# A change to a kernel

A Trainium2 kernel in raw Bass. Each change is traced through the code before it is run; then its result is given, and at the end why.

## The inputs

From the reference program:

~~~python
D_MODEL = 1024
BATCH = 1
SEQ = 512
DEPTH = 1
D_MIX = D_MODEL
GDN_HEADS = 4
GDN_DK = 128
GDN_DV = 128
GDN_QK = GDN_HEADS * GDN_DK
GDN_V = GDN_HEADS * GDN_DV
GDN_CONV = 4
GDN_CHUNK = 64
CF_CH = D_MIX - GDN_V
CF_KERNEL = 31
N_EXPERTS = 32
TOP_K = 4
D_FF = D_MODEL
SWIGLU_LIMIT = 7.0
SWIGLU_ALPHA = 1.702
MOE_BLOCK = 128
NORM_EPS = 1e-6
OFF_Q = 0
OFF_K = OFF_Q + GDN_QK
OFF_V = OFF_K + GDN_QK
OFF_Z = OFF_V + GDN_V
OFF_B = OFF_Z + GDN_V
OFF_A = OFF_B + GDN_HEADS
OFF_CF = OFF_A + GDN_HEADS
IN_COLS = OFF_CF + 2 * CF_CH
kernel_name = "hybrid_gdn_conformer_moe_block"
_drawn_inputs = setup_inputs
def setup_inputs(seed: int = 0) -> dict:
    key = jax.random.key(seed)
    ks = jax.random.split(key, 20)
    f32 = jnp.float32
    nrm = lambda k, shape, sc: jax.random.normal(k, shape, f32) * sc
    return {
        "x": jax.random.normal(ks[0], (BATCH, SEQ, D_MODEL), f32),
        "attn_norm_w": 1.0 + nrm(ks[1], (DEPTH, D_MODEL), 0.02),
        "w_in": nrm(ks[2], (DEPTH, D_MODEL, IN_COLS), D_MODEL ** -0.5),
        "gdn_conv_w": nrm(ks[3], (DEPTH, GDN_CONV, 2 * GDN_QK + GDN_V), GDN_CONV ** -0.5),
        "gdn_a_log": jnp.log(jax.random.uniform(ks[4], (DEPTH, GDN_HEADS), f32, 1.0, 16.0)),
        "gdn_dt_bias": nrm(ks[5], (DEPTH, GDN_HEADS), 0.1),
        "gdn_norm_w": 1.0 + nrm(ks[6], (DEPTH, GDN_DV), 0.02),
        "cf_dw_w": nrm(ks[7], (DEPTH, CF_KERNEL, CF_CH), CF_KERNEL ** -0.5),
        "cf_dw_b": nrm(ks[8], (DEPTH, CF_CH), 0.02),
        "cf_ln_w": 1.0 + nrm(ks[9], (DEPTH, CF_CH), 0.02),
        "cf_ln_b": nrm(ks[10], (DEPTH, CF_CH), 0.02),
        "w_out": nrm(ks[11], (DEPTH, D_MIX, D_MODEL), D_MIX ** -0.5),
        "ffn_norm_w": 1.0 + nrm(ks[12], (DEPTH, D_MODEL), 0.02),
        "w_router": nrm(ks[13], (DEPTH, D_MODEL, N_EXPERTS), D_MODEL ** -0.5),
        "b_router": nrm(ks[14], (DEPTH, N_EXPERTS), 0.01),
        "w_gate_up": nrm(ks[15], (DEPTH, N_EXPERTS, D_MODEL, 2 * D_FF), D_MODEL ** -0.5),
        "b_gate_up": nrm(ks[16], (DEPTH, N_EXPERTS, 2 * D_FF), 0.02),
        "w_down": nrm(ks[17], (DEPTH, N_EXPERTS, D_FF, D_MODEL), D_FF ** -0.5),
        "b_down": nrm(ks[18], (DEPTH, N_EXPERTS, D_MODEL), 0.02),
        "final_norm_w": 1.0 + nrm(ks[19], (D_MODEL,), 0.02),
    }
def setup_inputs(seed=0):
    import zlib
    import numpy as np
    out = dict(_drawn_inputs(seed))
    spreads = {}
    factors = {'gdn_dt_bias': 4.383, 'b_gate_up': 5.714, 'b_down': 6.606, 'final_norm_w': 2.831}
    for name, (base, spread) in spreads.items():
        noise = np.random.default_rng([zlib.crc32(name.encode()), seed]).standard_normal(out[name].shape)
        drawn = base * np.exp(spread * noise) if base else spread * noise
        out[name] = __import__('jax').numpy.asarray(drawn.astype(out[name].dtype))
    for name, factor in factors.items():
        out[name] = (out[name] * factor).astype(out[name].dtype)
    return out
~~~

## The kernel

This version passes the check below. Parts that the changes do not touch are left out, as marked.

~~~python
from contextlib import ExitStack
import concourse.bass as bass
from concourse import mybir
F32 = mybir.dt.float32
I32 = mybir.dt.int32
BF16 = mybir.dt.bfloat16
ALU = mybir.AluOpType
ACT = mybir.ActivationFunctionType
AX_X = mybir.AxisListType.X
P = 128
CHUNK = 64
TOP_K = 4
# ... lines 13 to 15 left out
GROUP = 32
GROUPS = 4
CAP = GROUP * GROUPS
STAGES = 4
def block_kernel(nc, x, attn_norm_w, w_in, gdn_conv_w, gdn_a_log, gdn_dt_bias, gdn_norm_w, cf_dw_w, cf_dw_b,
                 cf_ln_w, cf_ln_b, w_out, ffn_norm_w, w_router, b_router, w_gate_up, b_gate_up, w_down,
                 b_down, final_norm_w, out):
    _, SEQ, D = x.shape
    H = gdn_a_log.shape[1]
    DK = gdn_norm_w.shape[1]
    QK = H * DK
    CF = cf_dw_w.shape[2]
    TAPS = cf_dw_w.shape[1]
    CONV = gdn_conv_w.shape[1]
    E = w_router.shape[2]
    T = SEQ // P
    KC = D // P
    CT = CF // P
# ... lines 34 to 36 left out
    PAD = TAPS - 1
# ... lines 38 to 40 left out
    SLOT = 2 * D
# ... lines 42 to 50 left out
    with ExitStack() as ctx:
        def sb(name, cols, dt=F32):
            return ctx.enter_context(nc.sbuf_tensor(name, [P, cols], dt))
        def sem(name):
            return ctx.enter_context(nc.semaphore(name))
        ring = sb("ring", 8 * SLOT)
        dslots = sb("dslots", 4 * SLOT)
# ... lines 58 to 60 left out
        qkbuf = sb("qkbuf", 2 * 2 * SEQ)
        vbuf = sb("vbuf", SEQ)
        intra = sb("intra", H * SEQ)
# ... lines 64 to 68 left out
        consts = sb("consts", 17 * P)
# ... lines 70 to 79 left out
        def view(t, start, *dims):
            n = 1
            for d in dims:
                n *= d
            v = t[:, start:start + n]
            names = "abcd"[:len(dims)]
            if len(dims) > 1:
                v = v.rearrange(f"p ({' '.join(names)}) -> p {' '.join(names)}",
                                **{names[i]: dims[i] for i in range(1, len(dims))})
            return v
# ... lines 90 to 96 left out
        ubuf = view(dslots, 0, CT, SEQ + PAD)
        o0 = CT * (SEQ + PAD)
        cacc = view(dslots, o0, CT, SEQ)
# ... lines 100 to 107 stand in the diff
        lmasksc = view(dslots, o0 + 2 * CHUNK, 5, CHUNK)
        assert o0 + 9 * CHUNK <= 4 * SLOT
        xn = view(convbuf, 0, 2, D)
        thbuf = convbuf[:, 2 * (SEQ + CONV - 1):]
        o0 = 2 * D
# ... lines 113 to 120 left out
        zr = view(zrows, 0, T, QK)
# ... lines 122 to 125 left out
        (ident, ones, triu, blk, half0, half1, strict, trif) = (consts[:, i * P:(i + 1) * P] for i in range(8))
# ... lines 127 to 129 left out
        epst = consts[:, 14 * P:14 * P + 1]
        zero1 = consts[:, 14 * P + 1:14 * P + 2]
        one1 = consts[:, 14 * P + 2:14 * P + 3]
        iota_e = consts[:, 14 * P + 32:14 * P + 64]
        thr = consts[:, 14 * P + 64:14 * P + 64 + ROUNDS_MAX - 1]
# ... lines 135 to 140 stand in the diff
            for d in dims:
# ... lines 142 to 145 left out
        PT = take(CT, 52)
# ... lines 147 to 165 left out
        Gm = view(kbg, 0, T, E)
# ... lines 167 to 170 left out
        S = view(sqbuf, 0, H, P)
        vn = view(sqbuf, SEQ, H, P)
# ... lines 173 to 184 stand in the diff
        xT = view(wq, CAP * 8, GROUPS, KC * GROUP)
# ... lines 186 to 198 left out
        bank = [ctx.enter_context(nc.psum_tensor(f"bank{i}", [P, 512], F32)) for i in range(8)]
# ... lines 200 to 206 left out
        param_in, gate_in, bias_in, late_in, wr_in = (sem(n) for n in
# ... lines 208 to 213 left out
        act_self, dve_self, pool_self = sem("act_self"), sem("dve_self"), sem("pool_self")
# ... lines 215 to 221 left out
        cnt_read = sem("cnt_read")
        ab_dve, ab_act, ga_ready, fold_ready = sem("ab_dve"), sem("ab_act"), sem("ga_ready"), sem("fold_ready")
        proj_done, proj_act, proj_dve = (sem(n) for n in ("proj_done", "proj_act", "proj_dve"))
# ... lines 225 to 230 left out
        a_ready, in_ready, kv_ready, qd_ready = (sem(n) for n in ("a_ready", "in_ready", "kv_ready", "qd_ready"))
        p_done, p_ready, xx_done, xx_ready = (sem(n) for n in ("p_done", "p_ready", "xx_done", "xx_ready"))
        uw_done, uw_ready = sem("uw_done"), sem("uw_ready")
        cacc_ready, mean_done, xc_ready, csq_ready, var_done, crs_ready, cy_ready, cth_ready, cmix_ready = (
            sem(n) for n in ("cacc_ready", "mean_done", "xc_ready", "csq_ready", "var_done", "crs_ready",
                             "cy_ready", "cth_ready", "cmix_ready"))
        ws_done, vn_ready, su_done, s_ready, o_done, o_copied = (sem(n) for n in (
            "ws_done", "vn_ready", "su_done", "s_ready", "o_done", "o_copied"))
        osq_ready, oss_ready, ors_ready, mix_ready, mix_turned, mixT_ready = (sem(n) for n in (
# ... lines 240 to 245 left out
        gm_ready, tg_ready, xnT_half = sem("gm_ready"), sem("tg_ready"), sem("xnT_half")
        gt_done, gt_copied, bd_done, acc_ready = (sem(n) for n in ("gt_done", "gt_copied", "bd_done", "acc_ready"))
        hot_ready, idx_done, idx_ready, gathered, xt_ready = (sem(n) for n in (
            "hot_ready", "idx_done", "idx_ready", "gathered", "xt_ready"))
        gu_used, hid_ready, g2_ready, sg_ready, act_ready = (sem(n) for n in (
            "gu_used", "hid_ready", "g2_ready", "sg_ready", "act_ready"))
        d_used, y_ready, scattered, y_last = sem("d_used"), sem("y_ready"), sem("scattered"), sem("y_last")
        d_last = sem("d_last")
        g2_last, sg_last, act_last = sem("g2_last"), sem("sg_last"), sem("act_last")
# ... lines 255 to 260 stand in the diff
            def mark(self, ins):
                ins.then_inc(self.s, 1)
                self.n += 1
            def settle(self):
                self.eng.wait_ge(self.s, self.n)
# ... lines 266 to 270 left out
        Z0 = Q0 + 3 * H
# ... lines 272 to 292 left out
        def unit_ap(u):
            return view(ring, (u % 8) * SLOT, KC, 256) if u < NU - 2 else view(ring, (u % 8) * SLOT, 4, 512)
        def tokens_left(engine, i):
            return engine.value_load(left[0:1, bass.ds(i, 1)], min_val=0, max_val=SEQ)
# ... lines 297 to 305 stand in the diff
            sp.dma_start(xr[:, 0, :], x2d[0:P, :]).then_inc(x_in[0], 16)
            for i, v in enumerate((cf_dw_b, cf_ln_w, cf_ln_b)):
                sp.dma_start(prow[TAPS + i:TAPS + i + 1, :], v).then_inc(param_in, 16)
# ... lines 309 to 328 left out
            def gate_up(i, c):
                sp.dma_start(view(ring, c * SLOT, SLOT), rows_of(i % E, c)).then_inc(slot_in[c], 16)
# ... lines 331 to 395 left out
        def _(pool):
# ... lines 397 to 472 left out
            for s in range(Q0, NT + 1):
                h, steps = gdn_of(s)
                if 0 in steps:
                    mask_decays(h)
# ... lines 477 to 486 stand in the diff
                    pool.wait_ge(oss_ready, t)
                nc.gpsimd.tensor_tensor(osq, osb[t % 2], osb[t % 2], ALU.mult).then_inc(osq_ready, 1)
# ... lines 489 to 586 left out
            tokens = tokens_left(pool, m + 1)
# ... lines 588 to 602 left out
        def _(act):
            own = Own(act, act_self)
            A = nc.scalar.activation
            act.preload_act_table_set("natural_log_exp_and_others")
            act.dma_start(prow[0:TAPS, :], cf_dw_w[0]).then_inc(param_in, 16)
# ... lines 608 to 613 stand in the diff
                own.mark(A(zrows[:, (t % 2) * D:(t % 2) * D + D], xr[:, t, :], ACT.Square,
# ... lines 615 to 618 left out
                A(rstdx[:, t:t + 1], rstdx[:, t:t + 1], ACT.Exp, scale=-0.5).then_inc(rstdx_ready, 1)
            act.dma_start(bgu_rows, b_gate_up[0]).then_inc(bias_in, 16)
# ... lines 621 to 696 left out
            def gdn(h, k):
# ... lines 698 to 706 left out
                if k == 3:
# ... lines 708 to 714 left out
                    ins.then_inc(kv_ready, 1)
                if k == GDN_STEPS - 1:
                    act.wait_ge(uw_done, h + 1)
                    A(uval[:, h, :, :], view(bank[3], 0, T, P), ACT.Copy).then_inc(uw_ready, 1)
# ... lines 719 to 724 stand in the diff
                    gdn(h, 0)
# ... lines 726 to 728 left out
                if s >= 2:
# ... lines 730 to 750 stand in the diff
                act.wait_ge(o_done, n + 1)
                if t >= 2:
                    act.wait_ge(mix_turned, t - 1)
                A(osb[t % 2][b:b + CHUNK, :, :], view(bank[3 + n % 2], 0, H, P)[ob:ob + CHUNK, :, :],
                  ACT.Copy).then_inc(o_copied, 1)
            def o_rstd(t):
                act.wait_ge(oss_ready, t + 1)
                if t >= 1:
                    act.wait_ge(mix_ready, t)
                own.mark(A(rsl, rso, ACT.Ln, bias=epst, scale=1.0 / DK))
                own.settle()
                A(rsl, rsl, ACT.Exp, scale=-0.5).then_inc(ors_ready, 1)
            def mixT_copy(t):
# ... lines 764 to 770 stand in the diff
                own.settle()
            def x2_rstd(t):
                own.mark(A(rstd2[:, t:t + 1], ss2[:, t:t + 1], ACT.Ln, bias=epst, scale=1.0 / D))
                own.settle()
                A(rstd2[:, t:t + 1], rstd2[:, t:t + 1], ACT.Exp, scale=-0.5).then_inc(rstd2_ready, 1)
# ... lines 776 to 783 left out
            def lgT_copy(t):
# ... lines 785 to 787 left out
                A(lgT, bank[5][:, 0:P], ACT.Copy).then_inc(lgT_copied, 1)
            def top_exp(t):
                act.wait_ge(mx_ready, t + 1)
# ... lines 791 to 815 stand in the diff
            xnT_copy(0)
# ... lines 817 to 830 left out
            xnT_copy(3)
# ... lines 832 to 839 stand in the diff
                gates = slot_gate.rearrange("p s g -> p (s g)")
                for g in range(GROUPS):
                    ins = A(yb[:, g, :], bank[4 + g // 2][:, (g % 2) * QD:(g % 2 + 1) * QD], ACT.Copy,
                            scale=gates[:, bass.ds(stage * GROUPS + g, 1)])
                ins.then_inc(y_ready, 1)
            def sigmoid_gate(visit):
                act.wait_ge(g2_ready, visit)
                A(sg, g2, ACT.Sigmoid, scale=ALPHA).then_inc(sg_ready, 1)
            act.sem_inc(y_ready, 1)
            sigmoid_gate(1)
            with act.Fori(1, m + 1) as i:
                sigmoid_gate(i + 1)
# ... lines 852 to 857 stand in the diff
            for g in range(GROUPS):
                act.wait_ge(g2_last, g + 1)
                A(sg[:, g, :], g2[:, g, :], ACT.Sigmoid, scale=ALPHA).then_inc(sg_last, 1)
            for g in range(GROUPS):
                act.wait_ge(d_last, g + 1)
                A(y_end[:, g, :], bank[g][:, 0:QD], ACT.Copy,
                  scale=slot_gate[:, (E - 1) % STAGES, g:g + 1]).then_inc(y_last, 1)
            act.dma_start(finw, final_norm_w.rearrange("(o d) -> o d", o=1).to_broadcast([P, D])).then_inc(
# ... lines 866 to 877 left out
        def _(dve):
# ... lines 879 to 930 left out
            def taps(n, j_max):
                for _ in range(n):
                    j, k = divmod(tap_at[0], TAPS)
                    if j > j_max or j >= CT:
                        return
                    if k == 0:
                        dve.wait_ge(proj_dve, j + 1)
                        own.mark(V.tensor_scalar(cacc[:, j, :], ubuf[:, j, 0:SEQ], PT[:, j, 0:1],
                                                 PT[:, j, TAPS:TAPS + 1], ALU.mult, ALU.add))
                    else:
                        own.settle()
                        own.mark(V.scalar_tensor_tensor(out=cacc[:, j, :], in0=ubuf[:, j, k:k + SEQ],
                                                        scalar=PT[:, j, k:k + 1], in1=cacc[:, j, :],
                                                        op0=ALU.mult, op1=ALU.add))
                    tap_at[0] += 1
                    if k == TAPS - 1:
                        own.settle()
                        dve.sem_inc(cacc_ready, 1)
# ... lines 949 to 977 left out
            def norm(s):
                kind, h, b = TILES[s]
                if kind != "qkv" or b == 2:
                    return
                dst = (qT[h % 2], kT[h % 2])[b]
                dve.wait_ge(rs_ready, 2 * h + b + 1)
                V.scalar_tensor_tensor(out=dst, in0=dst, scalar=0.5 * (DK ** -0.5 if b == 0 else 1.0),
                                       in1=sq[b], op0=ALU.mult, op1=ALU.mult).then_inc(norm_ready, 1)
# ... lines 986 to 995 left out
            def gdn(h, k):
# ... lines 997 to 1019 left out
                if k == 2:
# ... lines 1021 to 1030 left out
                    V.scalar_tensor_tensor(out=X, in0=X, scalar=-1.0, in1=bcm(identc), op0=ALU.mult,
                                           op1=ALU.add).then_inc(xx_ready, 1)
                    dve.wait_ge(xx_ready, XX_STEPS * h + 1)
                    V.transpose(XT[:, :, :], X[:, :, :]).then_inc(xx_ready, 1)
                if 5 <= k < 15:
                    s = LEVELS[1 + (k - 5) // 2]
                    if k % 2 == 1:
# ... lines 1038 to 1044 stand in the diff
                h, steps = gdn_of(s)
# ... lines 1046 to 1048 left out
                jobs = []
                tap = lambda n: (lambda: taps(n, CT - 1 if s >= Q0 else (s - 2) // 2))
                if p >= 0:
                    jobs += [tap(2) if p >= Z0 else lambda: conv4(p), lambda: None, lambda: silu(p)]
# ... lines 1053 to 1126 stand in the diff
                pair = PAIRS[t % 2]
# ... lines 1128 to 1166 left out
            def gates_of(t):
                dve.wait_ge(ex_ready, 2 * t + 2)
                own.mark(V.reciprocal(sums[:, 1:2], sums[:, 0:1]))
                own.settle()
# ... lines 1171 to 1194 stand in the diff
            tgv = view(tg, 0, T * E, 6)
# ... lines 1196 to 1292 left out
            def add_bias(t):
                dve.wait_ge(bd_done, t + 1)
                V.tensor_tensor(x2[:, t, 0:HALF], BIAS_PAIR[0][:, :], x2[:, t, 0:HALF], ALU.add)
                V.tensor_tensor(x2[:, t, HALF:D], BIAS_PAIR[1][:, :], x2[:, t, HALF:D], ALU.add
                                ).then_inc(acc_ready, 1)
            dve.wait_ge(first_in, 32)
# ... lines 1299 to 1314 stand in the diff
            dve.sem_inc(hid_ready, GROUPS)
# ... lines 1316 to 1327 left out
            def act_part(e, visit, base):
# ... lines 1329 to 1331 left out
                def biased(out, half):
                    bias = bgu[:, half * KC:(half + 1) * KC, bass.ds(e, 1)]
                    bias = bias.rearrange("p b o -> p (b o)").rearrange("p (b o) -> p b o", o=1)
# ... lines 1335 to 1371 left out
            def last_act():
# ... lines 1373 to 1385 left out
                def biased(out, g, half):
                    bias = bgu[:, half * KC:(half + 1) * KC, E - 1:E].to_broadcast([P, KC, GROUP])
# ... lines 1388 to 1399 left out
                def product(g):
# ... lines 1401 to 1403 left out
                    V.scalar_tensor_tensor(out=actT[:, g, :], in0=u2[:, g, :], scalar=1.0, in1=g2[:, g, :],
                                           op0=ALU.add, op1=ALU.mult).then_inc(act_last, 1)
                turn_at = {0: turn(0)}
                for g in range(GROUPS):
                    limits(g)
# ... lines 1409 to 1414 stand in the diff
            dve.wait_ge(acc_ready, T)
            for k in range(TOP_K - 1):
                dve.wait_ge(plane_in[k], 16)
                for t in range(T):
                    if k >= 1:
                        dve.wait_ge(added, (k - 1) * T + t + 1)
                    V.tensor_tensor(fin[:, t, :], fin[:, t, :], PLANES[k][:, t, :], ALU.add).then_inc(added, 1)
# ... lines 1422 to 1436 left out
        def _(pe):
# ... lines 1438 to 1467 left out
            def gates(k):
# ... lines 1469 to 1475 left out
                else:
# ... lines 1477 to 1479 left out
                    M(bank[4][:, 64:64 + TH], triu, g, start=True, stop=True)
                    M(bank[4][:, 96:96 + TH], blk, g, start=True, stop=True)
                    M(bank[4][:, 128:128 + TH], half0, g, start=True, stop=True)
# ... lines 1483 to 1489 stand in the diff
                if kind == "cf":
                    pe.wait_ge(proj_dve, a + 1)
                elif kind == "qkv":
                    pe.wait_ge(proj_act, CT + 3 * a + b + 1)
                else:
                    pe.wait_ge(proj_dve, CT + a + 1)
# ... lines 1496 to 1526 left out
            def gdn(h, k):
# ... lines 1528 to 1579 left out
                if k == 15:
                    pe.wait_ge(xx_ready, XX_STEPS * h + XX_STEPS)
                    pe.wait_ge(kv_ready, h + 1)
# ... lines 1583 to 1586 left out
                    for t, f in TF:
                        r = slice(f * CHUNK, (f + 1) * CHUNK)
                        ins = M(bank[4 + 2 * f][:, t * CHUNK:(t + 1) * CHUNK], kbgv[r, t, :], XT[r, t, :],
# ... lines 1590 to 1595 stand in the diff
                for c in range(KC):
# ... lines 1597 to 1599 left out
                    if s == 2 and c == 1:
# ... lines 1601 to 1623 stand in the diff
                    pe.wait_ge(o_copied, n - 1)
                for h in range(H):
                    ins = M(bank[3 + n % 2][:, h * P:(h + 1) * P], wqT[:, h, n, :], S[:, h, :],
                            start=(h == 0), stop=False, skip_group_check=True)
                ins.then_inc(ws_done, 1)
            def su(n):
                t, f = divmod(n, 2)
                b = CHUNK * f
                ob = CHUNK - b
                if n == 0:
                    pe.wait_ge(uw_ready, 3 * H)
                    pe.wait_ge(qd_ready, H)
                    new = uval[:, :, 0, :]
                else:
                    pe.wait_ge(vn_ready, n)
                    new = vn
                for h in range(H):
                    ins = M(bank[5][:, h * P:(h + 1) * P], ktail[b:b + CHUNK, h, t, :], new[b:b + CHUNK, h, :],
                            start=True, stop=True)
                ins.then_inc(su_done, 1)
                for h in range(H):
                    ins = M(bank[3 + n % 2][ob:ob + CHUNK, h * P:(h + 1) * P],
                            intraT[b:b + CHUNK, h, t, :], new[b:b + CHUNK, h, :],
                            start=(n == 0 and h == 0), stop=True, skip_group_check=True)
                ins.then_inc(o_done, 1)
# ... lines 1649 to 1655 left out
            def outp(t, k0, k1):
                pair = PAIRS[t % 2]
                for k in range(k0, k1):
                    kc, half = divmod(k, 2)
                    c = (kc + H) % KC
                    if k == 0 and t >= 2:
                        pe.wait_ge(x2_ready, t - 1)
# ... lines 1663 to 1668 stand in the diff
                        pe.wait_ge(mixT_ready, t + 1)
                    lhs = mixT[t % 2][:, c, :] if c < H else cacc[:, c - H, t * P:(t + 1) * P]
                    w = view(ring, (4 + c // 2) * SLOT, 2, D)[:, c % 2, half * HALF:(half + 1) * HALF]
                    ins = M(pair[half][:, :], lhs, w, start=(kc == 0), stop=(kc == KC - 1))
                if k1 == 16:
                    ins.then_inc(op_done, 1)
# ... lines 1675 to 1699 left out
            def logits_turn(t):
                pe.wait_ge(lgT_copied, t + 1)
                if t == 0:
                    pe.wait_ge(mixT_ready, T)
                else:
# ... lines 1705 to 1735 stand in the diff
            outp(2, 8, 16)
# ... lines 1737 to 1765 left out
            def idx_mm(e, hot_wait):
# ... lines 1767 to 1771 left out
                                start=(t == 0), stop=(t == T - 1))
# ... lines 1773 to 1782 stand in the diff
                    pe.wait_ge(gt_copied, 1)
                if t >= 1:
                    pe.wait_ge(acc_ready, t)
                for half in range(2):
# ... lines 1787 to 1793 stand in the diff
            def gu_mm(c, g, first=False):
                w = view(ring, c * SLOT, 2, D)
# ... lines 1796 to 1802 left out
            def gate_up(i, first=False, pairs=range(0, KC, 2), known=None):
                tokens = tokens_left(pe, i) if known is None else known
                for c0 in pairs:
                    if first and c0 in EARLY:
                        pe.wait_ge(early_in, 32)
                    else:
                        landed_before = 32 if c0 in EARLY else 48
                        pe.wait_ge(slot_in[c0], i * 16 + landed_before)
                        pe.wait_ge(slot_in[c0 + 1], i * 16 + landed_before)
                    by_bank = c0 == 0
                    if by_bank:
                        if not first:
                            pe.wait_ge(hid_ready, i * GROUPS + 1)
                        for c in (c0, c0 + 1):
                            gu_mm(c, 0, first)
                    with pe.If(tokens > 2 * GROUP):
                        if by_bank and first:
                            pe.wait_ge(xt_ready, 2)
                        elif by_bank:
                            pe.wait_ge(hid_ready, i * GROUPS + 2)
                        for c in (c0, c0 + 1):
                            gu_mm(c, 2, first)
                        with pe.If(tokens > 3 * GROUP):
                            if by_bank and not first:
                                pe.wait_ge(hid_ready, i * GROUPS + 3)
                            for c in (c0, c0 + 1):
                                gu_mm(c, 3, first)
                    if by_bank and not first:
                        pe.wait_ge(hid_ready, i * GROUPS + GROUPS)
                    for c in (c0, c0 + 1):
                        for g in (1,) if by_bank else range(2):
                            ins = gu_mm(c, g, first)
                        ins.then_inc(gu_used, 1)
# ... lines 1836 to 1843 stand in the diff
                    if known is None and c0 == 4:
                        pe.wait_ge(idx_ready, i + 2)
                        idx_mm((i + 2) % E, (i + 3) * (T + 1) - 1)
# ... lines 1847 to 1866 left out
                    down_mm(u, 1).then_inc(d_used, 1)
# ... lines 1868 to 1874 stand in the diff
                pe.wait_ge(act_ready, i)
                pe.wait_ge(y_ready, i)
                tokens = tokens_left(pe, i - 1)
# ... lines 1878 to 1888 stand in the diff
                    c = 2 * u + cc
# ... lines 1890 to 1932 left out
~~~

## The check

Each version is built for the chip and then run in the instruction-level simulator with its race detector on. The run must end, and the outputs must be finite and agree with the reference within bounds. A version can fail by a data race, a semaphore race, a deadlock, NaN or inf, wrong values, a read of memory that it has not written, or a refusal by the build. The simulator fills memory that was never written with NaN and refuses most reads of bytes that still belong to an earlier tile. The race detector takes semaphore waits and drains, with what follows from them, as order. Queue order serves between TensorE's matmuls and transposes, except in the row-tile case below; on another engine it does not order a compute instruction's write after an earlier compute instruction's read, whatever the distance. It also counts as data races, when nothing orders them, two engines on one PSUM bank and 32-partition quadrant, reads included; two matmuls from different row tiles of one tiling mode into one bank and quadrant; and two Pool instructions in which different Q7 cores both read or both write the same 16 partitions, the cores being counted from each operand's start partition. A wait on an engine's compute instruction covers its earlier compute instructions. Most reads of SBUF or PSUM bytes last written under another tensor's name are refused, padding included.

## Change 1, to the kernel above

~~~diff
--- before.py
+++ after.py
@@ -100,8 +100,8 @@
         o0 += CT * SEQ
         HS = T * CHUNK
         Am, X, XT, Pm, DT, Dm = (view(dslots, o0 + i * HS, T, CHUNK) for i in range(6))
-        assert o0 + 5 * SEQ + P <= 3 * SLOT + SLOT // 2
-        o0 = 3 * SLOT + SLOT // 2
+        assert o0 + 6 * SEQ <= 4 * SLOT - 9 * CHUNK
+        o0 = 4 * SLOT - 9 * CHUNK
         identc, lmask1c, lmask2c, lmask4c, lmask8c, lmask16c, lmask32c, strictc, triuc = (
             dslots[:, o0 + i * CHUNK:o0 + (i + 1) * CHUNK] for i in range(9))
         lmaskc = {2: lmask2c, 4: lmask4c, 8: lmask8c, 16: lmask16c, 32: lmask32c}
@@ -135,6 +135,8 @@
         past = consts[:, 15 * P + 4:15 * P + 5]
         tokp = consts[:, 15 * P + 5:15 * P + 6]
         rank0 = consts[:, 15 * P + 8:15 * P + 8 + T]
+        normcol = consts[:, 15 * P + 16:15 * P + 17]
+        normhalf = consts[:, 15 * P + 17:15 * P + 18]
         off = [0]
         def take(*dims):
             n = 1
@@ -173,12 +175,12 @@
         osb = [view(dslots, CT * (SEQ + PAD) + CT * SEQ + i * SEQ, H, P) for i in range(2)]
         osq = view(dslots, CT * (SEQ + PAD) + CT * SEQ + 2 * SEQ, H, P)
         mixT = [view(dslots, CT * (SEQ + PAD) + CT * SEQ + (3 + i) * SEQ, H, P) for i in range(2)]
-        normrow = view(dslots, CT * (SEQ + PAD) + CT * SEQ + 5 * SEQ, P)
+        csum = dslots[:, 4 * SLOT - 9 * CHUNK - SEQ:4 * SLOT - 9 * CHUNK - SEQ + SEQ]
         router = take(KC, E)
         assert off[0] <= 2048, off[0]
         lgT = vbuf[:, 0:P]
         GT = vbuf[0:E, :]
-        bdn = intra[0:E, 0:D]
+        bdn = qkbuf[0:E, 0:D]
         ab_sb = thbuf[:, 0:SEQ]
         prow = qkbuf[0:52, 0:CF]
         xg = view(wq, 0, GROUPS, QD)
@@ -255,6 +257,7 @@
         fss_ready, fin_ready, pool_step, landed = (sem(n) for n in ("fss_ready", "fin_ready", "pool_step",
                                                                     "landed"))
         router_ready, rows_known = sem("router_ready"), sem("rows_known")
+        norm_halved, csum_ready = sem("norm_halved"), sem("csum_ready")
         class Own:
             def __init__(self, eng, s):
                 self.eng, self.s, self.n = eng, s, 0
@@ -297,9 +300,11 @@
         def visits_less_two(engine):
             return engine.value_load(n_iter[0:1, 0:1], min_val=E - 2, max_val=E * ROUNDS_MAX - 2)
         def bank_of(s):
-            return bank[s % 3]
+            return bank[s % 3] if s < Z0 else bank[(s - Z0) % 2]
+        MEAN_BANK = bank[2]
+        MEAN_AT, VAR_AT = Z0, Z0 + 1
         PAIRS = [(bank[0], bank[1]), (bank[2], bank[7])]
-        BIAS_PAIR = (bank[4], bank[5])
+        BIAS_PAIR = (bank[6], bank[7])
         block = ctx.enter_context(nc.Block())
         @block.sync
         def _(sp):
@@ -477,10 +482,12 @@
                 i = s - 1 - Q0
                 if 0 <= i < 3 * H and i % 3 < 2:
                     square(*divmod(i, 3))
-            pool.wait_ge(xc_ready, CT)
-            for j in range(CT):
-                nc.gpsimd.tensor_tensor(ubuf[:, j, 0:SEQ], cacc[:, j, :], cacc[:, j, :], ALU.mult).then_inc(
-                    csq_ready, 1)
+                if s == MEAN_AT:
+                    pool.wait_ge(cacc_ready, 2)
+                    own.mark(nc.gpsimd.tensor_tensor(csum, cacc[:, 0, :], cacc[:, 1, :], ALU.add))
+                    own.settle()
+                    pool.wait_ge(cacc_ready, 3)
+                    nc.gpsimd.tensor_tensor(csum, csum, cacc[:, 2, :], ALU.add).then_inc(csum_ready, 1)
             for t in range(T):
                 pool.wait_ge(o_copied, 2 * t + 2)
                 if t >= 1:
@@ -608,6 +615,7 @@
             act.dma_start(wab, win[:, :, OFF_BA:OFF_BA + 2 * H]).then_inc(gate_in, 16)
             act.dma_start(dtb, gdn_dt_bias[0:1, :].to_broadcast([P, H])).then_inc(gate_in, 16)
             act.dma_start(nA, gdn_a_log[0:1, :].to_broadcast([P, H])).then_inc(gate_in, 16)
+            act.dma_start(normcol, gdn_norm_w.rearrange("o p -> p o")).then_inc(late_in, 16)
             act.wait_ge(consts_ready, 1)
             for t in range(T):
                 act.wait_ge(x_in[t], 16)
@@ -719,6 +727,23 @@
                     d = wqT[:, h, :, :].rearrange("p (t f) c -> p t f c", f=2)
                     A(d[:, :, 0, 0:CHUNK], view(bank[4], 0, T, CHUNK), ACT.Copy).then_inc(uw_ready, 1)
                     A(d[:, :, 1, CHUNK:P], view(bank[6], 0, T, CHUNK), ACT.Copy).then_inc(uw_ready, 1)
+            def conf_square():
+                for j in range(CT):
+                    act.wait_ge(xc_ready, j + 1)
+                    A(ubuf[:, j, 0:SEQ], cacc[:, j, :], ACT.Square).then_inc(csq_ready, 1)
+            def conf_rstd():
+                act.wait_ge(var_done, 1)
+                own.mark(A(csum, MEAN_BANK[:, :], ACT.Ln, bias=epst, scale=1.0 / CF))
+                own.settle()
+                A(csum, csum, ACT.Exp, scale=-0.5).then_inc(crs_ready, 1)
+            def conf_affine():
+                for j in range(CT):
+                    act.wait_ge(cy_ready, j + 1)
+                    own.mark(A(cacc[:, j, :], cacc[:, j, :], ACT.Identity, scale=PT[:, j, 32:33],
+                               bias=PT[:, j, 33:34]))
+                for j in range(CT):
+                    act.wait_ge(act_self, own.n - CT + j + 1)
+                    A(ubuf[:, j, 0:SEQ], cacc[:, j, :], ACT.Tanh).then_inc(cth_ready, 1)
             for s in range(NT + 1):
                 h, steps = gdn_of(s)
                 if 0 in steps:
@@ -730,21 +755,18 @@
                     tile_rs(s - 2)
                 if 3 in steps:
                     gdn(h, 3)
+                if s == MEAN_AT + 3:
+                    conf_affine()
                 if GDN_STEPS - 1 in steps:
                     gdn(h, GDN_STEPS - 1)
+                if s == MEAN_AT:
+                    conf_square()
+                if s == VAR_AT:
+                    conf_rstd()
                 if s == 5:
                     act.wait_ge(bias_turned, 1)
                     A(bgu.rearrange("p a b -> p (a b)"), bank[5][:, :], ACT.Copy).then_inc(bias_ready, 1)
-            act.wait_ge(a_ready, H)
-            act.dma_start(normrow, gdn_norm_w[0:1, :].to_broadcast([P, P])).then_inc(late_in, 16)
             act.preload_act_table_set("natural_log_exp_and_others")
-            def conf_rstd():
-                crs = vbuf[:, :]
-                act.wait_ge(var_done, 1)
-                act.wait_ge(kv_ready, H)
-                own.mark(A(crs, bank[0][:, :], ACT.Ln, bias=epst, scale=1.0 / CF))
-                own.settle()
-                A(crs, crs, ACT.Exp, scale=-0.5).then_inc(crs_ready, 1)
             def o_copy(n):
                 t, f = divmod(n, 2)
                 ob, b = (CHUNK, 0) if f == 0 else (0, CHUNK)
@@ -764,7 +786,9 @@
                 act.wait_ge(mix_turned, t + 1)
                 if t >= 2:
                     act.wait_ge(op_done, t - 1)
-                A(mixT[t % 2], view(bank[6], 0, H, P), ACT.Copy).then_inc(mixT_ready, 1)
+                if t == 0:
+                    act.wait_ge(norm_halved, 1)
+                A(mixT[t % 2], view(bank[6], 0, H, P), ACT.Copy, scale=normhalf).then_inc(mixT_ready, 1)
             def x2_square(t):
                 act.wait_ge(x2_ready, t + 1)
                 own.mark(A(zrows[:, 0:D], x2[:, t, :], ACT.Square, accum_out=ss2[:, t:t + 1]))
@@ -791,25 +815,13 @@
                 A(lgd, lgd, ACT.Exp).then_inc(ex_ready, 1)
                 A(e4, e4, ACT.Exp, accum_out=sums[:, 0:1]).then_inc(ex_ready, 1)
             for n in range(2 * T):
+                if n in (4, 6):
+                    mixT_copy(n // 2 - 2)
                 o_copy(n)
-                if n == 2:
-                    conf_rstd()
-                    mixT_copy(0)
-                if n == 3:
-                    for j in range(CT):
-                        act.wait_ge(cy_ready, j + 1)
-                        own.mark(A(cacc[:, j, :], cacc[:, j, :], ACT.Identity, scale=PT[:, j, 32:33],
-                                   bias=PT[:, j, 33:34]))
-                    for j in range(CT):
-                        act.wait_ge(act_self, own.n - CT + j + 1)
-                        A(ubuf[:, j, 0:SEQ], cacc[:, j, :], ACT.Tanh).then_inc(cth_ready, 1)
-                    act.preload_act_table_set("natural_log_exp_and_others")
-                if n == 4:
-                    mixT_copy(1)
-                if n % 2 == 1:
-                    o_rstd(n // 2)
-            act.dma_start(bdn, b_down[0]).then_inc(bias_in, 16)
+                if n in (2, 4, 6):
+                    o_rstd(n // 2 - 1)
             mixT_copy(2)
+            o_rstd(T - 1)
             act.wait_ge(mix_ready, T)
             x2_square(0)
             x2_rstd(0)
@@ -832,8 +844,7 @@
             x2_rstd(3)
             lgT_copy(3)
             top_exp(3)
-            act.wait_ge(gt_done, 1)
-            A(GT, bank[7][0:E, :], ACT.Copy).then_inc(gt_copied, 1)
+            act.dma_start(bdn, b_down[0]).then_inc(bias_in, 16)
             act.wait_ge(route_ready, 1)
             m = visits_less_two(act)
             def results(stage):
@@ -852,6 +863,8 @@
                 act.wait_ge(d_used, i * 4 + 4)
                 act.wait_ge(landed, i * 16)
                 results((i - 1) % STAGES)
+            act.wait_ge(gt_done, 1)
+            A(GT, bank[7][0:E, :], ACT.Copy).then_inc(gt_copied, 1)
             act.wait_ge(d_used, m * 4 + 8)
             act.wait_ge(landed, m * 16 + 16)
             results((E - 2) % STAGES)
@@ -1038,7 +1051,25 @@
                         level(h, s)
                     else:
                         level_x(h, s)
+            def conf_center():
+                assert tap_at[0] == CT * TAPS
+                dve.wait_ge(mean_done, 1)
+                for j in range(CT):
+                    V.scalar_tensor_tensor(out=cacc[:, j, :], in0=MEAN_BANK[:, :], scalar=-1.0 / CF,
+                                           in1=cacc[:, j, :], op0=ALU.mult, op1=ALU.add).then_inc(xc_ready, 1)
+            def conf_scale():
+                dve.wait_ge(crs_ready, 1)
+                for j in range(CT):
+                    dve.wait_ge(csq_ready, j + 1)
+                    V.tensor_tensor(cacc[:, j, :], cacc[:, j, :], csum, ALU.mult).then_inc(cy_ready, 1)
+            def conf_silu():
+                for j in range(CT):
+                    dve.wait_ge(cth_ready, j + 1)
+                    V.scalar_tensor_tensor(out=cacc[:, j, :], in0=ubuf[:, j, 0:SEQ], scalar=1.0,
+                                           in1=cacc[:, j, :], op0=ALU.add, op1=ALU.mult).then_inc(cmix_ready, 1)
             dve.wait_ge(masks_ready, 1)
+            dve.wait_ge(late_in, 16)
+            V.tensor_scalar(normhalf, normcol, 0.5, None, ALU.mult).then_inc(norm_halved, 1)
             own.mark(V.tensor_copy(tri16, trif))
             own.mark(V.tensor_copy(ones16, ones))
             for s in range(NT + 1):
@@ -1053,74 +1084,58 @@
                 if s >= 2:
                     if 0 in steps:
                         steps = [0, 1, 2, 3]
-                        jobs = [jobs[0], lambda: None, lambda: None, jobs[2], lambda: norm(s - 2), tap(1)]
+                        jobs = [jobs[0], lambda: None, lambda: None, jobs[2], lambda: norm(s - 2), tap(2)]
                     elif steps:
                         jobs[1] = tap(1)
-                        jobs += [tap(1), tap(1), lambda: norm(s - 2), tap(3)]
+                        jobs += [tap(2), tap(1), lambda: norm(s - 2), tap(3)]
                     else:
-                        jobs += [tap(4), lambda: norm(s - 2), tap(3)]
+                        jobs += [tap(4), lambda: norm(s - 2), tap(5)]
+                if s == MEAN_AT:
+                    jobs += [conf_center]
+                if s == MEAN_AT + 2:
+                    jobs += [conf_scale]
+                if s == MEAN_AT + 4:
+                    jobs += [conf_silu]
                 for n in range(max(len(steps), len(jobs))):
                     if n < len(steps):
                         gdn(h, steps[n])
                     if n < len(jobs):
                         jobs[n]()
-            while tap_at[0] < CT * TAPS:
-                taps(1, CT)
-            def conf_center():
-                dve.wait_ge(mean_done, 1)
-                for j in range(CT):
-                    V.scalar_tensor_tensor(out=cacc[:, j, :], in0=bank[1][:, :], scalar=-1.0 / CF,
-                                           in1=cacc[:, j, :], op0=ALU.mult, op1=ALU.add).then_inc(xc_ready, 1)
             def router_scale():
                 dve.wait_ge(wr_in, 48)
                 for r in range(2):
                     ins = V.tensor_tensor(router[:, CT * r:CT * (r + 1), :], router[:, CT * r:CT * (r + 1), :],
                                           PT[:, :, 48 + r:49 + r].to_broadcast([P, CT, E]), ALU.mult)
                 ins.then_inc(router_ready, 1)
-            def conf_scale():
-                dve.wait_ge(crs_ready, 1)
-                for j in range(CT):
-                    dve.wait_ge(csq_ready, j + 1)
-                    V.tensor_tensor(cacc[:, j, :], cacc[:, j, :], vbuf[:, :], ALU.mult).then_inc(cy_ready, 1)
-            def conf_silu():
-                for j in range(CT):
-                    dve.wait_ge(cth_ready, j + 1)
-                    V.scalar_tensor_tensor(out=cacc[:, j, :], in0=ubuf[:, j, 0:SEQ], scalar=1.0,
-                                           in1=cacc[:, j, :], op0=ALU.add, op1=ALU.mult).then_inc(cmix_ready, 1)
-            def z_weight():
-                dve.wait_ge(late_in, 16)
-                dve.wait_ge(proj_dve, CT + T)
-                for t in range(T):
-                    zt = zr[:, t, :].rearrange("p (h c) -> p h c", h=H)
-                    own.mark(V.scalar_tensor_tensor(
-                        out=zt, in0=zt, scalar=0.5,
-                        in1=normrow.rearrange("p (o c) -> p o c", o=1).to_broadcast([P, H, P]),
-                        op0=ALU.mult, op1=ALU.mult))
-            def rec(n):
+            def first_state():
+                dve.wait_ge(su_done, 1)
+                V.tensor_copy(S, view(bank[5], 0, H, P)).then_inc(s_ready, H)
+            def new_values(n):
                 t, f = divmod(n, 2)
                 b = CHUNK * f
-                if n == 0:
-                    dve.wait_ge(su_done, 1)
-                    V.tensor_copy(S, view(bank[5], 0, H, P)).then_inc(s_ready, H)
-                    return
                 dve.wait_ge(ws_done, n)
                 V.tensor_tensor(vn[b:b + CHUNK, :, :], uval[b:b + CHUNK, :, t, :],
                                 view(bank[3 + n % 2], 0, H, P)[b:b + CHUNK, :, :], ALU.subtract
                                 ).then_inc(vn_ready, 1)
+            def state(n):
+                t, f = divmod(n, 2)
                 dve.wait_ge(su_done, n + 1)
                 for h in range(H):
                     V.scalar_tensor_tensor(out=S[:, h, :], in0=S[:, h, :],
                                            scalar=gtB[:, f, t * H + h:t * H + h + 1],
                                            in1=view(bank[5], 0, H, P)[:, h, :], op0=ALU.mult,
                                            op1=ALU.add).then_inc(s_ready, 1)
-            def gated(t):
+            def out_sums(t):
                 dve.wait_ge(osq_ready, t + 1)
                 V.tensor_reduce(rso, osq, AX_X, ALU.add).then_inc(oss_ready, 1)
+            def out_norm(t):
                 dve.wait_ge(ors_ready, t + 1)
                 o = osb[t % 2]
                 own.mark(V.tensor_tensor(o, o, rsl.rearrange("p (h o) -> p h o", o=1).to_broadcast([P, H, P]),
                                          ALU.mult))
-                own.settle()
+            def out_gate(t):
+                own.settle()
+                o = osb[t % 2]
                 V.tensor_tensor(o, o, zr[:, t, :].rearrange("p (h c) -> p h c", h=H), ALU.mult
                                 ).then_inc(mix_ready, 1)
             def residual(t):
@@ -1171,24 +1186,35 @@
                 dve.wait_ge(gate_ready, t + 1)
                 V.scalar_tensor_tensor(out=Gm[:, t, :], in0=lgd, scalar=sums[:, 1:2], in1=Msk[:, t, :],
                                        op0=ALU.mult, op1=ALU.mult).then_inc(gm_ready, 1)
-            rec(0)
-            conf_center()
-            rec(1)
-            z_weight()
-            rec(2)
-            gated(0)
-            rec(3)
-            conf_scale()
-            rec(4)
-            conf_silu()
-            gated(1)
-            rec(5)
+            first_state()
+            new_values(1)
+            state(1)
+            new_values(2)
+            state(2)
+            out_sums(0)
+            new_values(3)
+            state(3)
+            out_norm(0)
+            new_values(4)
+            out_gate(0)
+            state(4)
+            out_sums(1)
+            new_values(5)
+            state(5)
+            out_norm(1)
+            new_values(6)
+            out_gate(1)
+            state(6)
+            out_sums(2)
+            new_values(7)
+            state(7)
+            out_norm(2)
+            out_gate(2)
             router_scale()
-            rec(6)
-            gated(2)
             residual(0)
-            rec(7)
-            gated(3)
+            out_sums(3)
+            out_norm(3)
+            out_gate(3)
             normed(0)
             residual(1)
             normed(1)
@@ -1299,16 +1325,12 @@
             first_turn(0)
             dve.wait_ge(gathered, 32)
             first_turn(1)
-            add_bias(0)
             dve.wait_ge(idx_done, 2)
             numbers(own.n, 1)
             own.n += STEPS_IDX
             hot(2)
             dve.wait_ge(hot_ready, 3 * T + 2)
             lower(2)
-            add_bias(1)
-            add_bias(2)
-            add_bias(3)
             m = visits_less_two(dve)
             xt_turn(1)
             TURNS = (0, 2, 3, 1)
@@ -1409,6 +1431,8 @@
                     if g + 1 < GROUPS:
                         turn_at[g + 1] = turn(g + 1)
                     product(g)
+            for t in range(T):
+                add_bias(t)
             dve.wait_ge(gu_used, m * KC + 2 * KC)
             dve.wait_ge(d_used, m * 4 + 4)
             last_act()
@@ -1483,7 +1507,10 @@
                     M(bank[4][:, 128 + TH:128 + 2 * TH], half1, g, start=True, stop=True
                       ).then_inc(gsum_done, 1)
             def free_bank(s):
-                p = s - 3
+                if s < Z0:
+                    p = s - 3
+                else:
+                    p = s - 2
                 if p < 0:
                     return
                 kind, a, b = TILES[p]
@@ -1590,6 +1617,18 @@
                                 start=True, stop=True)
                     ins.then_inc(uw_done, 1)
             AT = {0: (1, 3, 5, 7, 8), 5: (2, 4, 5, 7, 8), 10: (1, 2, 4, 5, 7, 8)}
+            def conf_mean():
+                pe.wait_ge(csum_ready, 1)
+                pe.wait_ge(proj_act, CT + 3 * H - 2)
+                M(MEAN_BANK[:, :], ones, csum, start=True, stop=False)
+                pe.wait_ge(cacc_ready, CT)
+                M(MEAN_BANK[:, :], ones, cacc[:, CT - 1, :], start=False, stop=True).then_inc(mean_done, 1)
+            def conf_var():
+                pe.wait_ge(xc_ready, CT)
+                for j in range(CT):
+                    pe.wait_ge(csq_ready, j + 1)
+                    ins = M(MEAN_BANK[:, :], ones, ubuf[:, j, 0:SEQ], start=(j == 0), stop=(j == CT - 1))
+                ins.then_inc(var_done, 1)
             for s in range(NT):
                 h, steps = gdn_of(s)
                 at = AT[steps[0]] if steps else ()
@@ -1601,23 +1640,16 @@
                         gates(1)
                     if s == 4 and c == 1:
                         bias_turn()
+                    if s == MEAN_AT and c == 3:
+                        conf_mean()
+                    if s == VAR_AT and c == 3:
+                        conf_var()
                     if c == 3 and s >= Q0 + 2:
                         if TILES[s - 2][0] == "qkv":
                             ssum(s - 2 - Q0)
                     for n, a in enumerate(at):
                         if a == c + 1:
                             gdn(h, steps[n])
-            def conf_mean():
-                pe.wait_ge(cacc_ready, CT)
-                pe.wait_ge(proj_dve, CT + T)
-                for j in range(CT):
-                    ins = M(bank[1][:, :], ones, cacc[:, j, :], start=(j == 0), stop=(j == CT - 1))
-                ins.then_inc(mean_done, 1)
-            def conf_var():
-                pe.wait_ge(csq_ready, CT)
-                for j in range(CT):
-                    ins = M(bank[0][:, :], ones, ubuf[:, j, 0:SEQ], start=(j == 0), stop=(j == CT - 1))
-                ins.then_inc(var_done, 1)
             def ws(n):
                 pe.wait_ge(s_ready, H * n)
                 if n >= 2:
@@ -1663,6 +1695,7 @@
                     if k == 0 and t == 0:
                         pe.wait_ge(cmix_ready, CT)
                         pe.wait_ge(crs_ready, 1)
+                        pe.wait_ge(proj_dve, CT + T)
                         for i in range(4):
                             pe.wait_ge(slot_in[4 + i], 32)
                     if c == 0 and half == 0:
@@ -1705,31 +1738,38 @@
                     pe.wait_ge(mx_ready, t)
                 TR(bank[6][:, 0:P], lgT, ident).then_inc(lg_done, 1)
             su(0)
-            conf_mean()
+            outp(0, 0, 1)
             ws(1)
+            outp(0, 1, 2)
             su(1)
+            outp(0, 2, 3)
             ws(2)
+            outp(0, 3, 4)
             su(2)
-            conf_var()
+            outp(0, 4, 5)
             ws(3)
+            outp(0, 5, 6)
+            su(3)
+            outp(0, 6, 8)
+            ws(4)
+            outp(1, 0, 1)
+            su(4)
             mix_turn(0)
-            su(3)
-            ws(4)
-            su(4)
-            outp(0, 0, 4)
+            outp(1, 1, 2)
             ws(5)
-            outp(0, 4, 8)
+            outp(1, 2, 3)
+            su(5)
+            outp(1, 3, 5)
+            ws(6)
+            outp(1, 5, 6)
+            su(6)
             mix_turn(1)
-            su(5)
-            outp(0, 8, 12)
-            ws(6)
-            outp(0, 12, 16)
-            su(6)
-            outp(1, 0, 4)
+            outp(1, 6, 8)
             ws(7)
-            outp(1, 4, 8)
+            outp(0, 8, 10)
+            su(7)
+            outp(0, 10, 16)
             mix_turn(2)
-            su(7)
             outp(1, 8, 16)
             outp(2, 0, 8)
             xn_turn(0)
@@ -1773,10 +1813,11 @@
                 ins.then_inc(idx_done, 1)
             pe.wait_ge(tg_ready, T + 2)
             idx_mm(0, T)
-            pe.wait_ge(cnt_read, 1)
-            for t in range(T):
-                ins = TR(bank[7][0:E, t * P:(t + 1) * P], Gm[:, t, :], ident)
-            ins.then_inc(gt_done, 1)
+            def gates_turn():
+                pe.wait_ge(cnt_read, 1)
+                for t in range(T):
+                    ins = TR(bank[7][0:E, t * P:(t + 1) * P], Gm[:, t, :], ident)
+                ins.then_inc(gt_done, 1)
             def routed_bias(t):
                 if t == 0:
                     pe.wait_ge(bias_in, 32)
@@ -1787,7 +1828,6 @@
                     ins = M(BIAS_PAIR[half][:, :], GT[:, t * P:(t + 1) * P], bdn[:, half * HALF:(half + 1) * HALF],
                             start=True, stop=True)
                 ins.then_inc(bd_done, 1)
-            routed_bias(0)
             pe.wait_ge(route_ready, 1)
             m = visits_less_two(pe)
             pe.sem_inc(d_used, 4)
@@ -1836,8 +1876,6 @@
                     if first and c0 == 0:
                         pe.wait_ge(idx_ready, 1)
                         idx_mm(1, 2 * T + 1)
-                    if first and c0 < 6:
-                        routed_bias(c0 // 2 + 1)
                     if first and c0 == 6:
                         pe.wait_ge(idx_ready, 2)
                         idx_mm(2, 3 * T + 2)
@@ -1868,7 +1906,6 @@
             tokens = tokens_left(pe, 0)
             pe.wait_ge(xt_ready, 1)
             gate_up(0, first=True, known=tokens)
-            pe.wait_ge(acc_ready, T)
             with pe.Fori(1, m + 1) as i:
                 pe.wait_ge(xt_ready, i + 2)
                 gate_up(i)
@@ -1878,11 +1915,19 @@
                 down(i - 1, tokens)
             tokens = tokens_left(pe, m + 1)
             pe.wait_ge(xt_ready, m + 3)
-            gate_up(m + 1, pairs=(0, 2), known=tokens)
+            pe.wait_ge(idx_ready, m + 3)
+            gates_turn()
+            gate_up(m + 1, pairs=(0,), known=tokens)
+            routed_bias(0)
+            gate_up(m + 1, pairs=(2,), known=tokens)
+            routed_bias(1)
             pe.wait_ge(act_ready, m + 1)
             pe.wait_ge(y_ready, m + 1)
             down(m, tokens_left(pe, m))
-            gate_up(m + 1, pairs=(4, 6), known=tokens)
+            routed_bias(2)
+            gate_up(m + 1, pairs=(4,), known=tokens)
+            routed_bias(3)
+            gate_up(m + 1, pairs=(6,), known=tokens)
             def last_down(u, g):
                 w = view(ring, u * SLOT, 2, D)
                 for cc in range(2):
~~~

### Trace

1. Hunks in order.
- Masks move to the end of `dslots`; `normcol` and `normhalf` are new in `consts`; `csum` replaces `normrow`; `bdn` moves from `intra` to `qkbuf`.
- New semaphores are `norm_halved` and `csum_ready`. From Z0, `bank_of` alternates banks 0 and 1, `MEAN_BANK` is bank 2, and `BIAS_PAIR` is banks 6 and 7.
- Pool: the squares go and the `csum` adds come in.
- ACT: `normcol` DMA; conformer square, rstd and affine inside the tile loop; `mixT_copy` scaled; recurrence copies reordered; `bdn` DMA and GT copy later.
- DVE: conformer parts inside the loop, more taps, recurrence split, `z_weight` gone, `add_bias` after the expert loop.
- PE: `free_bank`, mean and variance in the loop, `outp` interleaved, gate turn and routed bias at the tail.

2. `dslots` holds 8192 columns. `ubuf` is 0..2168, `cacc` 2168..4216, the six 256-column work areas 4216..5752, `osb`/`osq` 4216..5752, `mixT` 5752..6776. `csum` is 7104..7616 and the masks 7616..8192. The assert gives 4216+3072=7288 <= 7616. `csum` crosses neither `mixT` nor the masks. `lmasksc` follows the new `o0`.

3. Tiles: 8 cf, 12 qkv, 4 z, so Q0=8, Z0=20, NT=24. Old rotation: s=17 bank 2, 18 bank 0, 19 bank 1. New: 20 bank 0, 21 bank 1, 22 bank 0, 23 bank 1. `p = s - 2` gives 18, 19, 20, 21, each the last user of that bank. Bank 2 last held tile 17 (a=3, b=0), freed at `CT + 3*3 + 0 + 1` = 14. `conf_mean` waits for `CT + 3 * H - 2` = 14. Exact.

4. Do the taps finish before `assert tap_at[0] == CT * TAPS` (124)? `norm(s - 2)` sits after the first steps, so a head can start only once its k tile is normed. That suggests s=12, 15, 18, 21. Tiles without steps give 9 taps: s=2..11 gives 90. A starting tile gives 2, the other two 7 each: s=12: 92, 13: 99, 14: 106, 15: 108, 16: 115, 17: 122, 18: 124. A start at 11 reaches 124 at s=19. Both fit before s=20. The `j_max` limit does not bind: after s=5 the count is 36 (j=1, limit 1).

5. Conformer data. Pool adds `cacc` 0 and 1 after `cacc_ready` 2, settles, adds `cacc` 2 after 3. PE sums `csum` and `cacc` 3, so all four count once. DVE centres after `mean_done`, which covers Pool's and PE's reads. `conf_square` waits for `xc_ready` j+1, past all tap reads of `ubuf`. `conf_var` rewrites bank 2 after `xc_ready` CT, so DVE's reads are over. ACT then overwrites `csum` after `var_done`; PE's mean read is earlier on the same queue. `conf_scale` waits for `crs_ready` and `csq_ready`. The tanh rewrites `ubuf` after `cy_ready`, hence after the variance matmuls. `conf_silu` waits for `cth_ready`. Each operand pair has at most one PSUM input, and Pool touches only SBUF.

6. Could these waits form a cycle? PE s=20 at c=3 waits for Pool and for taps issued by DVE by s=19. DVE ends s=20 with the centre; ACT ends s=20 with the square, after its gdn parts. PE s=21 at c=3 waits for both. ACT ends s=21 with rstd; DVE ends s=22 with the scale. PE at s=22 and s=23 needs z tiles 20 and 21, whose DVE job is `silu(p)`, third in the list and ahead of the appended conformer job. ACT's affine at s=23 needs DVE s=22; DVE's silu is at s=24, which `range(NT + 1)` includes. Every edge points back.

7. First `outp` use of the banks: bank 2 was last read by `conf_rstd`, and `outp(0, 0, 1)` waits for `crs_ready`. Banks 0 and 1 held z tiles, closed by the added `pe.wait_ge(proj_dve, CT + T)`. The first eight k values use c = 4..7, only `cacc`, covered by `cmix_ready`.

8. Recurrence around t=0. PE: `ws(4)` needs `s_ready` 16 from `state(3)` and `o_copied` 3. DVE: `new_values(4)`, `out_gate(0)`, `state(4)`. PE: `su(4)` then `mix_turn(0)`, needing `mix_ready` 1, already ahead of `state(4)`. `out_norm(0)` needs `ors_ready` 1, which ACT gives at n=2 after `o_copy(2)`. ACT at n=4 runs `mixT_copy(0)`, then `o_copy(4)`, whose wait is `mix_turned` 1. PE's `ws(5)` needs only `o_copied` 4. No cycle.

9. Middle and last trips. `mix_turn(1)` follows `su(6)` and needs `out_gate(1)`, behind `new_values(6)` and `ws(6)`. ACT n=6 copies it, and its `o_rstd(2)` waits for `oss_ready` 3, from `out_sums(2)` after `state(6)`. `mixT_copy(2)` needs `op_done` 1; `outp(0, 10, 16)` precedes `mix_turn(2)`. `o_rstd(T - 1)` needs `oss_ready` 4 and `mix_ready` 3; DVE does `out_gate(2)` and `residual(0)` first, and `op_done` 1 exists. `rso` is rewritten only after the earlier `ors_ready`, and `rsl` only after `mix_ready`.

10. `z_weight` is removed. The factor 0.5·norm is per value column, which after the turn is the partition; `scale=normhalf` is a [P, 1] operand, so the product is equal. The z rows now have no separate wait before `out_gate`. Its `own.settle()` follows the marked `out_norm`, an instruction later than DVE's z writes, and a wait on it covers them. `normhalf` is covered by `norm_halved`, `normcol` by `late_in` 16. Other initial writes to those `consts` columns are not printed.

11. Tail counts. PE issues `idx_mm` 0, 1, 2 and then i+2 for i=1..m, in all m+3. The new `idx_ready` wait is m+3. Is there an increment for the last? DVE's prologue makes three, one per `numbers` call, and its loop would make one per trip. That would give 3+m = m+3, but the loop's calls are not printed.

12. GT: PE turns into bank 7, ACT copies after its loop on `gt_done`, and `routed_bias(0)` waits for `gt_copied`. ACT has raised `y_ready` to m+1 by then, so `down(m)` is not held. DVE's `add_bias(t)` raises `acc_ready` for `routed_bias(t+1)`; all four come before pair 6, while DVE's wait for every `gu_used` comes after `add_bias(3)`. `down` results use banks 4 and 5 and last results banks 0 to 3, so the removed `acc_ready` wait guarded nothing left. The bias reads one PSUM tensor per add.

13. Lifetimes: `Gm` in `kbg` and `bdn` in `qkbuf` must now live beside the expert loop, and GT in `vbuf` beside the last experts' work. Other views of these buffers are left out. The DMA into `qkbuf` follows `top_exp(3)`, long after q and k are used, and the total for `bias_in` stays 32.

14. No printed line yields a fault. The riskiest new access is PE's bank-2 mean at s=20, closed by `pe.wait_ge(proj_act, CT + 3 * H - 2)`. What stays open is the `idx_ready` m+3 count and the lifetime of `Gm`, both on lines left out. The forecast is a pass, with that reserve.

Verdict before the run: it passes the check (chance of passing: 71 in 100).

### Result

The version passed the check. It also gave the right result on a Trainium2 chip.

## Why change 1 passed

A near version failed with a data race:

~~~text
PsumBankConflict: PSUM bank conflict (core 0): PE WRITE(bank2) and the earlier DVE READ(bank2) both use PSUM bank 2, partitions 0-31, and nothing orders them: the earlier instruction is DVE instruction #288 and engine PE is only synchronized with DVE instructions through #285.
[cut]
~~~

From that version to this one:

~~~diff
--- before.py
+++ after.py
@@ -816,12 +816,11 @@
                 A(e4, e4, ACT.Exp, accum_out=sums[:, 0:1]).then_inc(ex_ready, 1)
             for n in range(2 * T):
+                if n in (4, 6):
+                    mixT_copy(n // 2 - 2)
                 o_copy(n)
-                if n == 2:
-                    mixT_copy(0)
-                if n == 4:
-                    mixT_copy(1)
-                if n % 2 == 1:
-                    o_rstd(n // 2)
+                if n in (2, 4, 6):
+                    o_rstd(n // 2 - 1)
             mixT_copy(2)
+            o_rstd(T - 1)
             act.wait_ge(mix_ready, T)
             x2_square(0)
@@ -1193,20 +1192,20 @@
             new_values(2)
             state(2)
+            out_sums(0)
             new_values(3)
-            out_sums(0)
             state(3)
+            out_norm(0)
             new_values(4)
-            out_norm(0)
+            out_gate(0)
             state(4)
-            out_gate(0)
+            out_sums(1)
             new_values(5)
-            out_sums(1)
             state(5)
+            out_norm(1)
             new_values(6)
-            out_norm(1)
+            out_gate(1)
             state(6)
-            out_gate(1)
+            out_sums(2)
             new_values(7)
-            out_sums(2)
             state(7)
             out_norm(2)
@@ -1626,4 +1625,5 @@
                 M(MEAN_BANK[:, :], ones, cacc[:, CT - 1, :], start=False, stop=True).then_inc(mean_done, 1)
             def conf_var():
+                pe.wait_ge(xc_ready, CT)
                 for j in range(CT):
                     pe.wait_ge(csq_ready, j + 1)
@@ -1753,21 +1753,21 @@
             outp(0, 6, 8)
             ws(4)
-            mix_turn(0)
             outp(1, 0, 1)
             su(4)
-            outp(1, 1, 3)
+            mix_turn(0)
+            outp(1, 1, 2)
             ws(5)
-            outp(1, 3, 4)
+            outp(1, 2, 3)
             su(5)
-            outp(1, 4, 6)
+            outp(1, 3, 5)
             ws(6)
+            outp(1, 5, 6)
+            su(6)
+            mix_turn(1)
             outp(1, 6, 8)
-            mix_turn(1)
-            su(6)
-            outp(0, 8, 12)
             ws(7)
-            outp(0, 12, 14)
+            outp(0, 8, 10)
             su(7)
-            outp(0, 14, 16)
+            outp(0, 10, 16)
             mix_turn(2)
             outp(1, 8, 16)
~~~

The place most easily broken is bank 2 between the mean and the variance. `conf_center` on DVE reads `MEAN_BANK` four times, each read raising `xc_ready` by 1. `conf_var` on PE then rewrites the same bank, beginning with a `start=True` matmul.

The line that keeps it right is `pe.wait_ge(xc_ready, CT)`, placed before the loop: all four reads are complete before PE writes.

Without it, the j=0 matmul waits only for `csq_ready` 1. ACT gives that after `act.wait_ge(xc_ready, j + 1)`, which is `xc_ready` 1, the first centre only.

The near version lacked that line. The other lines that differ reorder the recurrence, the copies and `outp`, and none of them orders `conf_var` after the centre reads. Its message has PE ordered only "through #285" while DVE #288 reads bank 2. Four consecutive ids, #285 to #288, fit the four centre instructions, so the pair is likely the first variance matmul and the last centre read.

The deciding rule is in the check's statement: two engines on one PSUM bank and 32-partition quadrant need order. The Trainium skill's page "PSUM — Partial Sum Buffer" describes the same collision as a hardware error. No chip run of the near version is shown; this version ran on the chip with the right result.

The trace in hindsight. The forecast was right. Step 5 decided it: it quotes `xc_ready` CT as the order between DVE's reads and the bank-2 rewrite, which is the near version's missing line. Step 14 put the main risk at the mean instead.

Step 8 is false in "PE's `ws(5)` needs only `o_copied` 4": it also waits for `s_ready` 20 (`H * n`), met by `first_state` and `state(1)` to `state(4)`. No cycle follows. Step 6's "third in the list" is not general: in a tile that starts a head the list puts `jobs[2]`, which is `silu(p)`, fourth. Its conclusion stands, since the conformer jobs are appended after it.

Step 4 inferred the head starts, and step 11 guessed the loop's `numbers` calls. Step 13 left the lifetimes of `Gm`, GT and `bdn` open on unprinted views. The pass leaves no failure from these in this run, without proving each inferred count.

To carry over. When a matmul reuses a PSUM bank that another engine reads in several instructions, check that the wait before the first write covers the last read, not just the read that feeds the first operand.
